# A change to a kernel

A Trainium2 kernel in raw Bass. Each change is traced through the code before it is run; then its result is given, and at the end why.

## The inputs

From the reference program:

~~~python
D_MODEL = 1024
BATCH = 1
SEQ = 256
DEPTH = 2
GRID_W = 64
CTX_LEN = 256
N_HEADS = 8
Q_LORA = 256
KV_LORA = 128
QK_NOPE = 64
QK_ROPE = 32
V_HEAD = 64
ATT_WIDTH = N_HEADS * V_HEAD
ATT_SCALE = (QK_NOPE + QK_ROPE) ** -0.5
ROPE_BASE = 10000.0
Q_BLOCK = 128
FOURIER_WIDTH = 256
POOL_WINDOWS = (2, 4, 8, 16)
POOL_GROUP = 64
POOL_WIDTH = POOL_GROUP * len(POOL_WINDOWS)
N_BRANCH = 3
IN_WIDTH = Q_LORA + KV_LORA + QK_ROPE + FOURIER_WIDTH + POOL_WIDTH + N_BRANCH * D_MODEL
SPLITS = (Q_LORA, Q_LORA + KV_LORA, Q_LORA + KV_LORA + QK_ROPE,
          Q_LORA + KV_LORA + QK_ROPE + FOURIER_WIDTH,
          Q_LORA + KV_LORA + QK_ROPE + FOURIER_WIDTH + POOL_WIDTH)
PEER_HEADS = 8
N_KEYS = 128
N_EXPERTS = N_KEYS * N_KEYS
PEER_QDIM = 256
PEER_TOPK = 16
TOKEN_BLOCK = 128
EPS = 1e-6
DEPTH_2 = 1
HEAD_DIM = 64
ATT_WIDTH_2 = D_MODEL // 2
RWKV_WIDTH = D_MODEL - ATT_WIDTH_2
ATT_HEADS = ATT_WIDTH_2 // HEAD_DIM
RWKV_HEADS = RWKV_WIDTH // HEAD_DIM
AAA_LORA = 64
def setup_inputs(seed=0):
    out = dict(first_inputs(seed))
    for name, value in second_inputs(seed + 1).items():
        if name != "x":
            out[name + "_2"] = value
    return out
def setup_inputs(seed=0):
    import zlib
    import numpy as np
    out = dict(_drawn_inputs(seed))
    spreads = {}
    factors = {'ctx': 3.729,
     'b_mod': 3.685,
     'norm1_g': 5.989,
     'norm2_g': 4.273,
     'b_gate': 8.0,
     'q_norm_g': 8.0,
     'kv_norm_g': 8.0,
     'pool_scale': 7.913,
     'final_g': 2.793,
     'norm1_g_2': 4.937,
     'q_norm_g_2': 8.0,
     'k_norm_g_2': 8.0,
     'w_decay_up_2': 7.856,
     'k_k_2': 5.664,
     'k_a_2': 4.375,
     'lnx_g_2': 8.0,
     'lnx_b_2': 33.274,
     'norm2_g_2': 8.0,
     'peer_w_query_2': 3.573,
     'peer_sub_keys1_2': 3.729,
     'peer_sub_keys2_2': 3.695,
     'peer_u_2': 4.027,
     'peer_v_2': 3.595}
    for name, (base, spread) in spreads.items():
        noise = np.random.default_rng([zlib.crc32(name.encode()), seed]).standard_normal(out[name].shape)
        drawn = base * np.exp(spread * noise) if base else spread * noise
        out[name] = __import__('jax').numpy.asarray(drawn.astype(out[name].dtype))
    for name, factor in factors.items():
        out[name] = (out[name] * factor).astype(out[name].dtype)
    return out
~~~

## The kernel

This version passes the check below. Parts that the changes do not touch are left out, as marked.

~~~python
import math
import numpy as np
import concourse.bass as bass
import concourse.mybir as mybir
from contextlib import ExitStack
F32 = mybir.dt.float32
U32 = mybir.dt.uint32
I32 = mybir.dt.int32
ALU = mybir.AluOpType
ACT = mybir.ActivationFunctionType
AX = mybir.AxisListType.X
M, AD, SU = ALU.mult, ALU.add, ALU.subtract
D = 1024
NEG = -3.0e38
ATT_SCALE = 96 ** -0.5
# ... lines 16 to 61 left out
GROUP0 = ("zeros", "ident", "iota")
GROUP1 = ("cos", "sin", "pool", "rcos", "rsin")
GROUP2 = ("dist", "lcnt", "tri", "msk", "sel", "selT", "hblk")
WIDTH = {"zeros": 16, "ident": 128, "iota": 16, "cos": 512, "sin": 512, "pool": 2048, "rcos": 32, "rsin": 32,
# ... lines 66 to 72 stand in the diff
GK = 16
LAG = GK + 2
NEXT = 128
class Ring:
    def __init__(self, ids):
        self.ids, self.turn = ids, 0
# ... lines 79 to 83 left out
        self.i, self.n, self.at, self.ap = i, n, at, ap
class Mem:
    def __init__(self, arena, *ranges):
        self.arena, self.free = arena, [list(r) for r in ranges]
# ... lines 88 to 103 left out
class Walk:
    def __init__(self, e, K):
        self.e, self.K, self.S = e, K, K.S
        self.got, self.put, self.known, self.latest, self.before = {}, {}, {}, None, None
        self.uses = [0] * 8
        self.rings = {k: Ring(v) for k, v in RINGS.items()}
        self.ring = self.rings["wide"]
        self.slots = {k: Ring(v) for k, v in SLOTS.items()}
# ... lines 112 to 116 left out
    def wait_ge(self, sem, value):
        if value > self.known.get(sem.name, 0):
            self.e.wait_ge(sem, value)
            self.known[sem.name] = value
    def next(self, sem, n=1):
        self.got[sem.name] = self.got.get(sem.name, 0) + n
        return sem, self.got[sem.name]
    def inc(self, sem, n=1):
        self.put[sem.name] = self.put.get(sem.name, 0) + n
        self.before, self.latest = self.latest, (sem, self.put[sem.name])
        return sem, n
# ... lines 128 to 130 left out
        at = self.before if inc else self.latest
# ... lines 132 to 134 left out
        self.K.marks[name] = self.latest
    def bank(self, ring=None):
        ring = ring or self.ring
        i = ring.ids[ring.turn % len(ring.ids)]
        ring.turn += 1
        self.uses[i] += 1
        return Bank(i, self.uses[i], self.K.psum[:, 512 * i:512 * i + 512])
    def vacant(self, b):
        return self.S.free[b.i], b.n - 1
    def full(self, b):
        return self.S.full[b.i], b.n
    def drained(self, b):
        return self.S.free[b.i], b.n
    def fill(self, b):
        self.before, self.latest = self.latest, (self.S.full[b.i], b.n)
        return self.S.full[b.i], 1
    def drain(self, b):
        self.before, self.latest = self.latest, (self.S.free[b.i], b.n)
        return self.S.free[b.i], 1
# ... lines 154 to 163 left out
    def weave(self, front, back, rate, rings=("front", "back"), slots=(None, None), done=()):
        ring, slot = self.ring, self.slot
# ... lines 166 to 195 left out
        self.ring, self.slot = ring, slot
    def at(self, cost, stage):
        for n, said in enumerate(stage):
            self.cost = cost[n] if isinstance(cost, list) else cost
            yield said
    def run(self, stage):
        for _ in stage:
# ... lines 203 to 221 left out
    def units_of(self, n):
        for _ in range(n):
            yield
    def begin(self):
        pass
    def modvec(self, l, at, js):
        yield from self.units_of(len(js))
    def modhalf(self, at, vectors):
        yield from self.units_of(4 * len(vectors) + 2)
# ... lines 231 to 254 left out
    def qkvs(self, l, m, jobs):
        yield from self.latents(l, m, *jobs[0])
        for n, job in enumerate(jobs):
            yield from self.products(l, m, *job)
            if n + 1 < len(jobs):
# ... lines 260 to 266 stand in the diff
        yield from self.units_of(8 * (3 + len(srcs)))
    def gate_first(self, l, MX, ga, ty, AT):
        yield from self.units_of(8)
    def project(self, l, who, MX, ty):
# ... lines 271 to 328 left out
    def main(self):
        K, A, NB = self.K, self.K.A, self.K.NB
        GR, BG, BCR, GR2 = K.GR, K.BG, K.BCR, K.GR2
        area = lambda *ranges: Mem(K.arena, *ranges)
# ... lines 333 to 335 left out
        def temps(mem):
            return dict(qt=mem(768), kt=mem(768), kvt=mem(1024), junk=mem(256), rt=mem(3, 128), CQ=mem(2, 128), CK=mem(128))
        def peer_top(mem):
            m = dict(SV=mem(16, 16), SI=mem(16, 16, dt=U32), SF=mem(16, 16), tmp=mem(4, 128), CA=mem(8, 256),
                     TS=mem(8, 16), TP=mem(8, 16, dt=U32), TI=mem(2, 8, 16, dt=U32), ES=mem(2, 8, 16), s8=mem(8), s8b=mem(8))
# ... lines 341 to 347 stand in the diff
        QT, AFP = m0(8, 256), m0(8, 256)
        AT, FT, PL = AFP[:, 0:4, :], AFP[:, 4:6, :], AFP[:, 6:8, :]
        T0 = BG + 9216
        mx = area((GR2, BG))
        HTx, KTx, VVx = mx(8, 256), mx(8, 256), mx(2, 512)
        def query_costs(q, p, d, g):
            first, pick = 4 * [q] + [p] + 5 * [d], 13 * [g]
# ... lines 355 to 357 left out
        def mix_rest(l, who, HT, HP):
# ... lines 359 to 361 left out
            mem = area((T0, NB))
# ... lines 363 to 368 left out
        def start1():
            self.affine(K.arena[:, T0:T0 + 64], 0, HTx)
            self.affine(K.arena[:, T0:T0 + 64], 1, HTc)
            self.fence()
            for c0, n in ((0, 512), (512, 416)):
                yield from self.tok_major(0, c0, n, lambda i: K.H2[:, i, c0:c0 + n], (HTx, HTc))
            self.fence()
            self.small_weights(0)
            tm = temps(area((T0, NB)))
            yield from self.qkvs(0, tm, [(t, zrow(t), QT if t < 2 else None, (KTx, KTc)[t // 2], (VVx, VVc)[t // 2]) for t in range(4)])
            self.small_done()
            self.fence()
            yield from self.attend(4, att_bufs(area((T0, NB))), QT, [(KTx, VVx), (KTc, VVc)], AT)
            self.fence()
        pm = area((after_c, NB))
        QA, pt, HTp = pm(16, 256), peer_top(pm), pm(8, 256)
        def ctx_mix(queries):
            yield from queries
            yield from self.at(pick_costs(1.2, 0.7, 1.0), self.peer_topk(0, 1, pt, QA))
            self.fence()
            tm = temps(area((T0, NB)))
            self.small_weights(0)
# ... lines 391 to 397 stand in the diff
            yield from self.at(pick_costs(1.2, 0.8, 1.2), self.peer_topk(0, 3, pt, QA))
            self.fence()
        MX, ga = K.arena[:, T0:T0 + 2048].rearrange("p (k n) -> p k n", n=256), K.arena[:, T0 + 2048:T0 + 4096].rearrange("p (k n) -> p k n", n=256)
        L1E = T0 + 4096
        def x_mix():
# ... lines 403 to 417 left out
            mem = area((L1E, NB))
# ... lines 419 to 432 left out
        self.run(self.modvec(0, NB - 2048, [2]))
        self.run(cols(1))
        self.run(self.modvec(0, NB - 2048, [3]))
# ... lines 436 to 442 stand in the diff
        done = self.until(queries, (0, 0))
        self.weave(self.gather([0, 1, 2, 3], tables, gelu, [(0, 0, 5), (0, 0, 5), (0, 1, 5), (0, 1, 5)]),
                   ctx_then_x(queries), RATE0, done=done)
        self.folded(4)
        self.fence()
        self.slot, self.ring = self.slots["three"], self.rings["wide"]
        self.keys_in()
        def x_second():
            yield from self.modulate(1, A["norm1_g"][1], 0, 1, HTx)
            self.fence()
            yield from self.tok_major(1, 256, 160, lambda i: K.H2[:, 2 + i, 256:416], (HTx,))
            self.fence()
            self.small_weights(1)
            tm = temps(area((BG, BG + 2048), (L1E, NB)))
            yield from self.qkvs(1, tm, [(t, zrow(t), None, KTx, VVx) for t in (2, 3)])
            self.small_done()
            self.fence()
            yield from self.attend(4, att_bufs(area((BG, BG + 2048), (L1E, NB))), QT, [(KTc, VVc), (KTx, VVx)], AT)
            self.fence()
            yield from self.gate_first(1, MX, ga, area((L1E, NB))(256), AT)
# ... lines 463 to 469 stand in the diff
        self.run(self.modulate(1, A["norm2_g"][1], 3, 0, HTc))
        self.fence()
        self.slot, self.ring = self.slots["two"], self.rings["back"]
# ... lines 473 to 489 left out
        self.weave(self.gather([0, 1], tables, gelu, [(1, 0, 5), (1, 0, 5)]), queries_then_second(queries), RATE1, done=done)
        self.folded(6)
        self.fence()
        self.slot, self.ring = self.slots["three"], self.rings["wide"]
# ... lines 494 to 509 left out
        self.weave(recur_and_first(), self.attend2(), 2.0, rings=("step", "attend"))
        self.fence()
        self.run(self.first_state())
        for bt in range(4):
            self.weave(self.steps(bt % 2, bt), preps(bt + 1) if bt < 3 else iter(()), 2.25, rings=("step", "prep"))
        self.fence()
        self.ring = self.rings["most"]
        self.run(self.close())
        self.fence()
        self.ring = self.rings["wide"]
# ... lines 520 to 525 left out
        self.slot, self.ring = self.slots["two"], self.rings["back"]
# ... lines 527 to 536 left out
def heads(a, n=64):
    return a.rearrange("p (h n) -> p h n", n=n)
def eight(a):
    return a.unsqueeze(2).to_broadcast([128, 8, 64])
def twice(a):
    return heads(a).unsqueeze(2).to_broadcast([128, 8, 2, 64])
def units4(a):
    return a.rearrange("p (n i) -> p n i", i=128)
# ... lines 545 to 556 left out
class Vector(Walk):
    def tt(self, o, a, b, op, inc=None, free=False):
        if not free:
            self.follow(inc)
        self.e.tensor_tensor(o, a, b, op).then_inc(*(inc or self.inc(self.S.vec)))
    def ts(self, o, a, s1, s2, op0, op1, inc=None, free=False):
        if not free:
            self.follow(inc)
        if s2 is None:
            self.e.tensor_scalar(o, a, s1, None, op0).then_inc(*(inc or self.inc(self.S.vec)))
        else:
            self.e.tensor_scalar(o, a, s1, s2, op0, op1).then_inc(*(inc or self.inc(self.S.vec)))
    def stt(self, o, a, s, b, op0, op1, inc=None, free=False, accum=None):
# ... lines 570 to 572 left out
    def copy(self, o, a, inc=None):
        self.follow(inc)
        self.e.tensor_copy(o, a).then_inc(*(inc or self.inc(self.S.vec)))
    def red(self, o, a, op, inc=None):
        self.follow(inc)
        self.e.tensor_reduce(o, a, AX, op).then_inc(*(inc or self.inc(self.S.vec)))
    def recip(self, o, a, inc=None):
        self.follow(inc)
        self.e.reciprocal(o, a).then_inc(*(inc or self.inc(self.S.vec)))
    def memset(self, o, v, inc=None):
# ... lines 583 to 588 left out
        K, S = self.K, self.S
# ... lines 590 to 592 left out
        self.tt(K.svb, K.svb, K.cv, M, inc=self.inc(S.silu))
# ... lines 594 to 597 left out
        K, S = self.K, self.S
        rs = K.small[:, t:t + 1]
# ... lines 600 to 610 left out
        K = self.K
        c = cols[:, 0:32].rearrange("p (j i w) -> p j i w", i=4, w=2)
        scale = cols[:, 32 + 8 * who:40 + 8 * who]
# ... lines 614 to 617 left out
    def modvec(self, l, at, js):
        K, S = self.K, self.S
        m = 2 if l < 2 else 1
        for j in js:
            bias, md = K.arena[0:m, at + 512 * (j % 2):at + 512 * (j % 2) + 512], K.arena[0:m, at + 1024 + 512 * (j % 2):at + 1536 + 512 * (j % 2)]
            b = self.bank()
            self.wait_ge(*self.full(b))
            self.wait_ge(*self.next(S.bias_in[j % 2], 16))
            stored = self.got.get(S.mod_out[j % 2].name, 0)
            if stored:
                self.wait_ge(S.mod_out[j % 2], stored)
            self.got[S.mod_out[j % 2].name] = stored + 16
            self.tt(md, b.ap[0:m, :], bias, AD, inc=self.drain(b))
            self.mark(("bias", l, j))
            yield
    def modhalf(self, at, vectors):
        K, S = self.K, self.S
        bias, md = K.arena[0:1, at:at + 512], K.arena[0:1, at + 512:at + 1024]
# ... lines 636 to 643 left out
        last = None
        for n in range(len(vectors)):
# ... lines 646 to 649 left out
            last = b
# ... lines 651 to 659 left out
        S = self.S
# ... lines 661 to 665 left out
        K, S = self.K, self.S
# ... lines 667 to 682 left out
    def tok_major(self, l, c0, n, dst, HTs):
        self.load()
        for i in range(2 * len(HTs)):
            b = self.bank()
            if i % 2 == 0:
                self.wait_ge(*self.full(b))
                self.copy(dst(i), b.ap[:, 0:n], inc=self.drain(b))
# ... lines 690 to 693 left out
        K = self.K
# ... lines 695 to 703 left out
        self.tt(x2, r[2], r[0], AD, inc=turned and self.inc(turned))
    def latents(self, l, m, t, z, QT, KT, VV):
        K, S = self.K, self.S
        parts = ([(0, 256)] if QT is not None else []) + ([(256, 128)] if KT is not None else [])
        for c0, w in parts:
            zc, rs = z[:, c0:c0 + w], K.small[:, 8 + c0 // 256:9 + c0 // 256]
# ... lines 710 to 713 left out
    def products(self, l, m, t, z, QT, KT, VV):
        for on, dst, w in ((QT, m["qt"], 384), (KT, m["kvt"], 512)):
            if on is not None:
                for j in range(2):
                    b = self.bank()
                    self.wait_ge(*self.full(b))
                    self.copy(dst[:, w * j:w * j + w], b.ap[:, 0:w], inc=self.drain(b))
                yield
    def turns(self, l, m, t, z, QT, KT, VV):
        S, n = self.S, t % 2
# ... lines 724 to 730 left out
        if KT is not None:
# ... lines 732 to 737 left out
            self.copy(kt3[:, :, 64:96], kr.unsqueeze(1).to_broadcast([128, 8, 32]), inc=self.inc(S.k_ready))
            self.copy(VV[:, n, :].rearrange("p (h c) -> p h c", c=64), kv3[:, :, 64:128])
            for j in range(2):
                self.bank()
# ... lines 742 to 778 stand in the diff
        for f in range(2):
            for c in range(2):
                self.bank()
            yield
        for c in range(2):
            b = self.bank()
            self.wait_ge(*self.full(b))
            self.copy(FT[:, c, :], b.ap[:, 0:256], inc=self.drain(b))
# ... lines 787 to 790 left out
        for g in range(4):
            r = slice(64 * (g % 2), 64 * (g % 2) + 64)
            b = self.bank()
            self.wait_ge(*self.full(b))
            self.ts(PL[r, g // 2, :], b.ap[r, 0:256], K.cols2[r, l, 27 + g // 2:28 + g // 2], None, M, None, inc=self.drain(b))
        yield
    def gates(self, l, srcs, MX, gs, ty, HT):
        for j in range(8):
            self.load()
            first = True
            for i in range(3):
# ... lines 802 to 807 left out
                self.wait_ge(*self.full(b))
                if first:
                    self.tt(MX[:, j, :], gs[i], b.ap[:, 0:256], M, inc=self.drain(b))
                else:
                    self.tt(ty, gs[i], b.ap[:, 0:256], M, inc=self.drain(b))
                    self.tt(MX[:, j, :], MX[:, j, :], ty, AD)
                first = False
                yield
    def gate_first(self, l, MX, ga, ty, AT):
        self.load()
        for j in range(8):
            b = self.bank()
            self.wait_ge(*self.full(b))
            self.tt(ty, ga[:, j, :], b.ap[:, 0:256], M, inc=self.drain(b))
            self.tt(MX[:, j, :], MX[:, j, :], ty, AD)
            yield
    def project(self, l, who, MX, ty):
        n0, g, g_in = self.row()
        self.wait_ge(*g_in)
        for c in range(2):
            self.load()
            for i in range(2):
                b = self.bank()
                self.wait_ge(*self.full(b))
                self.tt(ty, b.ap, g[:, 512 * c:512 * c + 512], M, inc=self.drain(b))
# ... lines 833 to 845 left out
    def peer_first(self, t, m, blk):
        S = self.S
        b = self.bank()
        yield
        self.wait_ge(*self.full(b))
# ... lines 851 to 854 left out
    def top16(self, v, ix, src, tmp, b=None):
        e, S, n = self.e, self.S, len(v)
# ... lines 857 to 877 left out
        for j in range(n):
            self.wait_ge(*step[j])
            last = b is not None and j == n - 1
# ... lines 881 to 883 left out
        K, S = self.K, self.S
# ... lines 885 to 926 left out
        K, S = self.K, self.S
# ... lines 928 to 971 left out
        K, S = self.K, self.S
# ... lines 973 to 983 left out
        K, S = self.K, self.S
        self.held = (n0, self.gr, g_in), (n1, sc, sc_in), (n2, self.sh, sh_in) = self.row(), self.row(), self.row()
# ... lines 986 to 998 left out
        K, S = self.K, self.S
        x, h, rs = K.XR[:, t, :], K.H2[:, t, :], K.small[:, t:t + 1]
        self.norm_scale(rs, D)
        self.stt(x, x, rs, K.final_g, M, M, inc=self.inc(S.final_x))
# ... lines 1003 to 1005 left out
        self.tt(h, h, self.sh, AD, inc=self.inc(S.modulated))
# ... lines 1007 to 1020 left out
        K = self.K
# ... lines 1022 to 1035 left out
        K, S = self.K, self.S
        ss, mx, nm, rs = K.small[:, 0:8], K.small[:, 8:16], K.small[:, 16:24], K.small[:, 24:32]
# ... lines 1038 to 1053 left out
        inner, out = Ring(self.ring.ids[:-1]), Ring(self.ring.ids[-1:])
        def scores(t, h):
            b = self.bank(inner)
            bi = K.BI[:, h % 2, :]
            if h > 1 or t:
                self.wait_ge(S.prob2, 8 * t + h - 1)
            self.stt(bi, K.dist[:, t, :], 2.0 ** -(h + 1), K.lcnt[:, t, :], M, AD)
            yield
            self.wait_ge(*self.full(b))
            self.stt(bi, b.ap[:, 0:256], 0.125, bi, M, AD, inc=self.drain(b))
            self.red(mx[:, h:h + 1], bi, ALU.max)
            self.ts(nm[:, h:h + 1], mx[:, h:h + 1], -1.0, None, M, None, inc=self.inc(S.row_max))
            yield
            yield
        def values(t, h):
            self.bank(inner)
            yield
            yield
            yield
# ... lines 1073 to 1085 left out
        K, S = self.K, self.S
# ... lines 1087 to 1139 left out
        K, S = self.K, self.S
# ... lines 1141 to 1151 left out
        self.tt(Q, K.ident.unsqueeze(1).to_broadcast([128, 4, 128]), Mt, SU, inc=self.inc(S.inverse0))
# ... lines 1153 to 1179 left out
        self.tt(Q, Q, units4(b.ap), SU, inc=self.drain(b))
# ... lines 1181 to 1184 left out
        self.memset(self.K.ST, 0.0, inc=self.inc(self.S.state))
        yield
    def steps(self, bf, bt):
        K, S = self.K, self.S
# ... lines 1189 to 1205 left out
        K, S = self.K, self.S
# ... lines 1207 to 1226 left out
class Tensor(Walk):
    zs, rows_of, latent_of = {}, {}, {}
    def mm(self, o, l, r, start, stop):
        return self.e.matmul(o, l, r, start=start, stop=stop)
    def turn4(self, b, src, fill=True):
        n = len(src)
        for i, (o, x) in enumerate(src):
            ins = self.e.transpose(o, x, self.K.ident)
            if i == n - 1 and fill:
                ins.then_inc(*self.fill(b))
# ... lines 1237 to 1242 left out
    def modvec(self, l, at, js):
        K = self.K
        m, c0 = (2, 0) if l < 2 else (1, 2)
        for j in js:
            s = self.load()
            w = s.ap.rearrange("p (k n) -> p k n", n=512)
            b = self.bank()
            self.wait_ge(*s.at)
            self.wait_ge(*self.vacant(b))
            for k in range(8):
                i = self.mm(b.ap[0:m, :], K.svb[:, k, c0:c0 + m], w[:, k, :], k == 0, k == 7)
            i.then_inc(*self.fill(b))
            self.rows_of[j] = b
            self.mark(("w", s.i, s.n))
            yield
    def modhalf(self, at, vectors):
        K, S = self.K, self.S
# ... lines 1260 to 1277 left out
        K, S = self.K, self.S
# ... lines 1279 to 1284 left out
    def modcols(self, at, cols, j):
        K = self.K
# ... lines 1287 to 1290 left out
        for i in range(4):
            ins = self.mm(b.ap[:, 2 * i:2 * i + 2], md[:, 128 * i:128 * i + 128], K.ident[0:2, 0:2], True, True)
# ... lines 1293 to 1295 left out
        K, S = self.K, self.S
# ... lines 1297 to 1307 left out
    def tok_major(self, l, c0, n, dst, HTs):
# ... lines 1309 to 1311 left out
        for i in range(2 * len(HTs)):
            HT = HTs[i // 2]
            b = self.bank()
            self.wait_ge(*self.vacant(b))
            for k in range(8):
                ins = self.mm(b.ap[:, 0:n], HT[:, k, 128 * (i % 2):128 * (i % 2) + 128], w[:, k, 0:n], k == 0, k == 7)
            ins.then_inc(*self.fill(b))
# ... lines 1319 to 1330 left out
        S = self.S
        parts = ([(0, 2)] if QT is not None else []) + ([(256, 1)] if KT is not None else [])
        for c0, nk in parts:
# ... lines 1334 to 1339 left out
    def products(self, l, m, t, z, QT, KT, VV):
        sq = self.sq
        if QT is not None:
            self.wait_ge(*self.drained(self.latent_of[0]))
            for j in range(2):
# ... lines 1345 to 1348 left out
                i.then_inc(*self.fill(bj))
            self.queries_in = bj
            yield
        if KT is not None:
            self.wait_ge(*self.drained(self.latent_of[256]))
            for j in range(2):
                bj = self.bank()
                self.wait_ge(*self.vacant(bj))
                self.mm(bj.ap, m["CK"], sq.ukv[:, 512 * j:512 * j + 512], True, True).then_inc(*self.fill(bj))
            yield
    def turns(self, l, m, t, z, QT, KT, VV):
        S = self.S
# ... lines 1361 to 1371 left out
        if KT is not None:
            kt3 = m["kt"].rearrange("p (h c) -> p h c", c=96)
            self.wait_ge(*self.next(S.k_ready))
            for j in range(2):
                bj = self.bank()
                self.wait_ge(*self.vacant(bj))
# ... lines 1378 to 1422 stand in the diff
        turned = []
        for f, km in enumerate((K.kcos, K.ksin)):
            for c in range(2):
# ... lines 1426 to 1429 left out
                i.then_inc(*self.fill(b))
# ... lines 1431 to 1434 left out
        for c in range(2):
# ... lines 1436 to 1442 left out
            i.then_inc(*self.fill(b))
            yield
        pooled = []
        for g in range(4):
# ... lines 1447 to 1450 left out
            i.then_inc(*self.fill(b))
            pooled.append(b)
            yield
        for g in range(4):
# ... lines 1455 to 1458 left out
            self.mm(b.ap[r, 0:256], sq.grp[:, g, :], pz[:, g, :], True, True).then_inc(*self.fill(b))
        self.small_done()
        yield
    def gates(self, l, srcs, MX, gs, ty, HT):
        for j in range(8):
            s = self.load()
            self.wait_ge(*s.at)
            for i in range(3):
# ... lines 1467 to 1469 left out
                for k in range(8):
                    ins = self.mm(b.ap[:, 0:256], wg[:, k, :], HT[:, k, :], k == 0, k == 7)
                ins.then_inc(*self.fill(b))
# ... lines 1473 to 1477 left out
                nk = BRANCH[i][1]
                o = (3584, 3072, 3328)[i]
                wy = s.ap[:, o:o + 128 * nk].rearrange("p (k n) -> p k n", n=128)
                for k in range(nk):
                    ins = self.mm(b.ap[:, 0:256], wy[:, k, :], srcs[i][:, k, :], k == 0, k == nk - 1)
                ins.then_inc(*self.fill(b))
# ... lines 1484 to 1486 left out
    def gate_first(self, l, MX, ga, ty, AT):
# ... lines 1488 to 1490 left out
        for j in range(8):
# ... lines 1492 to 1495 left out
            i.then_inc(*self.fill(b))
# ... lines 1497 to 1499 left out
    def project(self, l, who, MX, ty):
        self.row()
        for c in range(2):
# ... lines 1503 to 1505 left out
            for i in range(2):
                b = self.bank()
                self.wait_ge(*self.vacant(b))
                for k in range(8):
                    ins = self.mm(b.ap, MX[:, k, 128 * i:128 * i + 128], w[:, k, :], k == 0, k == 7)
# ... lines 1511 to 1515 left out
        S = self.S
# ... lines 1517 to 1534 left out
        K = self.K
# ... lines 1536 to 1544 left out
        for _ in range(5):
# ... lines 1546 to 1548 left out
        for _ in range(ha, hb, 4):
            for _ in range(5):
                yield
        for _ in range(6):
# ... lines 1553 to 1559 left out
        K, S = self.K, self.S
# ... lines 1561 to 1583 left out
        for _ in range(3):
            self.row()
    def second_norm(self, t):
        K, S = self.K, self.S
# ... lines 1588 to 1597 left out
        K = self.K
# ... lines 1599 to 1614 left out
        K = self.K
# ... lines 1616 to 1632 left out
        K, S = self.K, self.S
# ... lines 1634 to 1642 left out
        inner, out = Ring(self.ring.ids[:-1]), Ring(self.ring.ids[-1:])
        def scores(t, h):
            b = self.bank(inner)
            self.wait_ge(*self.vacant(b))
            self.mm(b.ap[:, 0:256], K.QT2[0:64, h, 128 * t:128 * t + 128], K.KT2[0:64, h, :], True, True).then_inc(*self.fill(b))
            yield
            yield
            yield
        def values(t, h, ab):
            b = self.bank(inner)
            self.wait_ge(S.prob2, 8 * t + h + 1)
            self.wait_ge(*self.vacant(b))
            self.turn4(b, [(b.ap[:, 128 * i:128 * i + 128], K.PB2[h % 2][:, 128 * i:128 * i + 128]) for i in range(2)])
            yield
            yield
            self.wait_ge(*self.drained(b))
            for i in range(2):
                ins = self.mm(ab.ap[:, 64 * h:64 * h + 64], K.PT2[h % 2][:, 128 * i:128 * i + 128], K.Z2[:, i, 1024 + 64 * h:1088 + 64 * h], i == 0, i == 1)
            if h == 7:
                ins.then_inc(*self.fill(ab))
            yield
# ... lines 1664 to 1673 left out
        K, S = self.K, self.S
# ... lines 1675 to 1713 left out
        K, S = self.K, self.S
# ... lines 1715 to 1778 left out
        prod(K.AR, Q, rows=pr)
# ... lines 1780 to 1786 left out
        K, S = self.K, self.S
# ... lines 1788 to 1829 left out
        K, S = self.K, self.S
# ... lines 1831 to 1841 left out
        K, S = self.K, self.S
# ... lines 1843 to 1849 left out
class Scalar(Walk):
    def act(self, o, i, f, inc=None, scale=1.0, bias=0.0, accum=None, free=False):
        if not free:
            self.follow(inc)
        self.e.activation(o, i, f, bias=bias, scale=scale, accum_out=accum).then_inc(*(inc or self.inc(self.S.act)))
    def evict(self, b, o, i, scale=1.0):
        self.wait_ge(*self.full(b))
        self.act(o, i, ACT.Copy, scale=scale, inc=self.drain(b))
    def fence(self):
        K, S = self.K, self.S
        self.act(K.token_s, K.token_s2, ACT.Copy, inc=self.inc(S.fence_scalar))
# ... lines 1861 to 1875 left out
        K, S = self.K, self.S
# ... lines 1877 to 1883 left out
        self.act(K.svb, K.cv, ACT.Sigmoid, inc=self.inc(S.silu_sig))
        self.wait_ge(*self.next(S.x_in, 16 * 5))
    def tables(self):
        K, S = self.K, self.S
# ... lines 1888 to 1892 left out
        K, S = self.K, self.S
# ... lines 1894 to 1901 left out
    def modvec(self, l, at, js):
        K, S = self.K, self.S
        m = 2 if l < 2 else 1
        for j in js:
            md = K.arena[0:m, at + 1024 + 512 * (j % 2):at + 1536 + 512 * (j % 2)]
            b = self.bank()
            self.wait_ge(*self.drained(b))
            latest = self.latest
            self.e.dma_start(K.modd[2 * l:2 * l + m, 512 * j:512 * j + 512], md).then_inc(*self.inc(S.mod_out[j % 2], 16))
            self.latest = latest
            yield
    def modhalf(self, at, vectors):
        K, S = self.K, self.S
# ... lines 1915 to 1920 left out
        last = None
        for n in range(len(vectors)):
# ... lines 1923 to 1927 left out
            last = b
# ... lines 1929 to 1934 left out
        S = self.S
        self.act(junk, x, ACT.Square, accum=o, inc=self.inc(S.norm_squares))
        self.wait_ge(*self.next(S.norm_mean))
        self.act(o, o, ACT.Sqrt, inc=self.inc(S.norm_root))
# ... lines 1939 to 1944 left out
        K, S = self.K, self.S
# ... lines 1946 to 1963 left out
    def latents(self, l, m, t, z, QT, KT, VV):
        K = self.K
        parts = ([(0, 256, 24, 2)] if QT is not None else []) + ([(256, 128, 26, 1)] if KT is not None else [])
        for c0, w, col, nk in parts:
            self.norm_scale(z[:, c0:c0 + w], K.small[:, 8 + c0 // 256:9 + c0 // 256], m["junk"][:, 0:w])
            b = self.bank()
            self.wait_ge(*self.full(b))
            for k in range(nk):
                o = m["CQ"][:, k, :] if nk == 2 else m["CK"]
                self.act(o, b.ap[:, 128 * k:128 * k + 128], ACT.Copy, scale=K.cols2[:, l, col + k:col + k + 1],
                         inc=self.drain(b) if k == nk - 1 else None)
# ... lines 1975 to 1981 left out
    def turns(self, l, m, t, z, QT, KT, VV):
        n = t % 2
        for dst in (QT, KT):
            if dst is not None:
                for j in range(2):
                    b = self.bank()
                    self.evict(b, dst[0:96, 4 * j:4 * j + 4, 128 * n:128 * n + 128], b.ap[0:96, :].rearrange("p (i n) -> p i n", n=128))
# ... lines 1989 to 2020 stand in the diff
            for c in range(2):
                b = self.bank()
                self.evict(b, cz[:, f, c, :], b.ap[:, 0:256], scale=1.0 if f == 0 else -1.0)
# ... lines 2024 to 2034 left out
    def gates(self, l, srcs, MX, gs, ty, HT):
        K = self.K
        used = [None] * 3
        for j in range(8):
            self.load()
            for i in range(3):
                b = self.bank()
                self.wait_ge(*self.full(b))
# ... lines 2043 to 2045 left out
                self.act(g_, b.ap[:, 0:256], ACT.Sigmoid, bias=K.cols2[:, l, 8 * i + j:8 * i + j + 1], inc=self.drain(b))
# ... lines 2047 to 2078 left out
        for _ in range(6):
            yield
    def peer_pick(self, t, ha, hb):
        K, S = self.K, self.S
        for _ in range(1 + 5 * len(range(ha, hb, 4)) + 6):
            yield
        gt = K.GT[:, t, 16 * ha:16 * hb].rearrange("p (h k) -> p h k", k=16)
        self.wait_ge(*self.next(S.gate_shift))
        self.act(gt, gt, ACT.Exp, inc=self.inc(S.gate_exp))
# ... lines 2088 to 2093 left out
        K, S = self.K, self.S
# ... lines 2095 to 2124 left out
        K, S = self.K, self.S
# ... lines 2126 to 2131 left out
    def second_norm(self, t):
        K, S = self.K, self.S
        x, h, rs = K.XR[:, t, :], K.H2[:, t, :], K.small[:, t:t + 1]
# ... lines 2135 to 2151 left out
        for _ in range(4):
# ... lines 2153 to 2155 left out
        K, S = self.K, self.S
        ss, nm, rs = K.small[:, 0:8], K.small[:, 16:24], K.small[:, 24:32]
# ... lines 2158 to 2166 left out
        def scores(t, h):
            self.bank(inner)
            yield
            yield
            self.wait_ge(*self.next(S.row_max))
            self.act(K.PB2[h % 2], K.BI[:, h % 2, :], ACT.Exp, bias=nm[:, h:h + 1], accum=rs[:, h:h + 1], inc=self.inc(S.prob2))
            yield
        def values(t, h):
            b = self.bank(inner)
            yield
            self.evict(b, K.PT2[h % 2], b.ap[:, 0:256])
            yield
            yield
# ... lines 2180 to 2288 left out
class Pool(Walk):
    def modhalf(self, at, vectors):
        K, A, S = self.K, self.K.A, self.S
        self.settled()
        for n, (l, j) in enumerate(vectors):
            cs = slice(512 * j, 512 * j + 512)
            rows = (A["w_mod"][l] if l < 2 else A["ada_w_2"][0])[:, cs].rearrange("(p k) n -> p k n", k=8)
            biases = A["b_mod"][l:l + 1, :] if l < 2 else A["ada_b_2"][0:1, :]
            for half in range(2):
                self.halves_in += 1
                if self.halves_in > 2:
                    self.wait_ge(*K.marks["sums", self.halves_in - 2])
                self.e.dma_start(K.wbuf[2][:, 2048 * half:2048 * half + 2048].rearrange("p (k n) -> p k n", n=512),
                                 rows[:, 4 * half:4 * half + 4, :]).then_inc(S.sums_in[half], 16)
            if n:
                self.wait_ge(*K.marks["sum bias", n - 1])
            self.e.dma_start(K.arena[0:1, at:at + 512], biases[0, cs].partition_broadcast(1)).then_inc(S.sum_bias, 16)
            yield from self.units_of(4)
        yield from self.units_of(2)
# ... lines 2308 to 2335 left out
class Sync(Walk):
# ... lines 2337 to 2348 left out
    def modvec(self, l, at, js):
        K, A, S = self.K, self.K.A, self.S
        m = 2 if l < 2 else 1
        src = A["w_mod"][l] if l < 2 else A["ada_w_2"][0]
        biases = A["b_mod"][l:l + 1, :] if l < 2 else A["ada_b_2"][0:1, :]
        if l:
            self.settled()
        for j in js:
            cs = slice(512 * j, 512 * j + 512)
            if j > 1:
                self.wait_ge(*K.marks["bias", l, j - 2])
            self.e.dma_start(K.arena[0:m, at + 512 * (j % 2):at + 512 * (j % 2) + 512],
                             biases[0, cs].partition_broadcast(m)).then_inc(S.bias_in[j % 2], 16)
            self.fetch(self.load(), lambda a: a.rearrange("p (k n) -> p k n", n=512), src[:, cs].rearrange("(p k) n -> p k n", k=8))
            yield
# ... lines 2364 to 2366 left out
    def small_weights(self, l):
        A = self.K.A
# ... lines 2369 to 2391 left out
    def second_consts(self):
        K, A, S = self.K, self.K.A, self.S
# ... lines 2394 to 2398 left out
    def second_mu(self):
        K, A, S = self.K, self.K.A, self.S
# ... lines 2401 to 2414 left out
    def second_rows(self):
        K, A, S = self.K, self.K.A, self.S
# ... lines 2417 to 2434 left out
def memory(nc, ctx, K):
    K.NB = NB = 53200
    K.arena = arena = ctx.enter_context(nc.sbuf_tensor("arena", [128, NB], F32))
# ... lines 2438 to 2502 left out
    ab = GR + 4096
# ... lines 2504 to 2525 left out
def semaphores(nc, ctx):
    S = Sems()
    one = lambda name: ctx.enter_context(nc.semaphore(name))
# ... lines 2529 to 2532 left out
    S.const_in, S.silu_sig, S.silu, S.x_in = one("const_in"), one("silu_sig"), one("silu"), one("x_in")
    S.sums_in, S.sum_bias, S.half_read = several("sums_in", 2), one("sum_bias"), one("half_read")
    S.bias_in, S.mod_out = several("bias_in", 2), several("mod_out", 2)
# ... lines 2536 to 2542 stand in the diff
    S.sum_read, S.tile_done, S.keys_in = one("sum_read"), one("tile_done"), one("keys_in")
    S.full, S.free = several("full", 8), several("free", 8)
    S.mu_in, S.second_in, S.rows_in, S.final_in, S.final_x = one("mu_in"), one("second_in"), one("rows_in"), one("final_in"), one("final_x")
# ... lines 2546 to 2551 left out
def program(nc, A, out, dbg):
    with ExitStack() as ctx:
# ... lines 2554 to 2559 left out
        def _(eng):
            Vector(eng, K).main()
        @block.tensor
        def _(eng):
            Tensor(eng, K).main()
        @block.scalar
        def _(eng):
            Scalar(eng, K).main()
        @block.gpsimd
        def _(eng):
            Pool(eng, K).main()
        @block.sync
        def _(eng):
# ... lines 2573 to 2602 left out
def build(nc, arrays, debug=None):
    A = {k: nc.dram_tensor("in_" + k, a.shape, mybir.dt.from_np(a.dtype), kind="ExternalInput").ap()
# ... lines 2605 to 2618 left out
~~~

## The check

Each version is built for the chip and then run in the instruction-level simulator with its race detector on. The run must end, and the outputs must be finite and agree with the reference within bounds. A version can fail by a data race, a semaphore race, a deadlock, NaN or inf, wrong values, a read of memory that it has not written, or a refusal by the build. The simulator fills memory that was never written with NaN and refuses most reads of bytes that still belong to an earlier tile.

## Change 1, to the kernel above

~~~diff
--- before.py
+++ after.py
@@ -66,7 +66,7 @@
          "dist": 512, "lcnt": 512, "tri": 512, "msk": 1024, "sel": 512, "selT": 512, "hblk": 8}
 RINGS = {"wide": [0, 1, 2, 3, 4, 5, 6, 7], "front": [0, 1, 2, 3], "back": [4, 5, 6, 7],
          "attend": [3, 4, 5, 6], "prep": [3, 4, 5], "step": [0, 1, 2],
-         "most": [0, 1, 2, 3, 4, 5], "few": [6, 7]}
+         "most": [0, 1, 2, 3, 4, 5], "five": [0, 1, 2, 3, 4], "few": [6, 7], "last": [5, 6, 7]}
 SLOTS = {"three": [0, 1, 2], "two": [0, 1], "third": [2]}
 BRANCH = (("w_oa", 4), ("w_ob", 2), ("w_oc", 2))
 ND = NU = 4
@@ -260,7 +260,10 @@
                 yield from self.latents(l, m, *jobs[n + 1])
             yield from self.turns(l, m, *job)
     def attend(self, nk, bufs, QT, kvs, AT):
-        yield from self.units_of(82)
+        yield from self.units_of(38)
+    def attend_rings(self):
+        ids = self.ring.ids
+        return Ring(ids[:2]), Ring(ids[2:-1]), Ring(ids[-1:])
     def spread(self, l, PL, FT, z, cz, pz):
         yield from self.units_of(9)
     def gates(self, l, srcs, MX, gs, ty, HT):
@@ -341,7 +344,7 @@
             m["TF"] = m["tmp"][:, 0:2, :].rearrange("p s (h k) -> p s h k", k=16)
             return m
         def att_bufs(mem):
-            return [mem(512) for _ in range(2)], [mem(512) for _ in range(2)], mem(512)
+            return [mem(4, 256) for _ in range(2)], [mem(512) for _ in range(3)]
         m0 = area((BG, NB))
         HTc, KTc, VVc = m0(8, 256), m0(8, 256), m0(2, 512)
         after_c = BG + 5120
@@ -391,7 +394,7 @@
             yield from self.at(1.4, self.qkvs(0, tm, [(t, zrow(t), QT, None, None) for t in (2, 3)]))
             self.small_done()
             self.fence()
-            yield from self.at(0.45, self.attend(2, att_bufs(area((T0, NB))), QT, [(KTc, VVc)], AT))
+            yield from self.at(0.97, self.attend(2, att_bufs(area((T0, NB))), QT, [(KTc, VVc)], AT))
             self.fence()
             yield from mix_rest(0, 1, HTc, HTc)
             yield from self.at(query_costs(2.8, 1.0, 0.8, 0.6), self.peer_q(0, 2, pt, HTc, QA))
@@ -436,7 +439,7 @@
         self.run(cols(2))
         self.run(cols(3))
         self.tables_there()
-        self.weave(start1(), self.modvec(0, NB - 2048, range(4, 12)), 0.13, slots=("two", "third"))
+        self.weave(start1(), self.modvec(0, NB - 2048, range(4, 12)), 0.2, rings=("five", "last"), slots=("two", "third"))
         self.run(mix_rest(0, 0, HTx, HTp))
         self.slot, self.ring = self.slots["two"], self.rings["back"]
         queries = self.at(query_costs(3.2, 1.2, 0.7, 0.5), self.peer_q(0, 0, pt, HTp, QA))
@@ -463,7 +466,7 @@
             self.fence()
             yield from self.project(1, 0, MX, area((L1E, NB))(512))
         vectors = [(2, j) for j in range(12)]
-        self.weave(x_second(), self.modhalf(K.H2R, vectors), 0.55, rings=("most", "few"), slots=("two", "third"))
+        self.weave(x_second(), self.modhalf(K.H2R, vectors), 0.85, rings=("most", "few"), slots=("two", "third"))
         self.fence()
         pm = area((BG + 2048, NB))
         QA, pt = pm(16, 256), peer_top(pm)
@@ -742,37 +745,37 @@
             yield
     def attend(self, nk, bufs, QT, kvs, AT):
         K, S = self.K, self.S
-        rs, nm, mx = K.small[:, 16:24], K.small[:, 24:32], K.small[:, 32:40]
-        PB, PT, at = bufs
-        inner, out = Ring(self.ring.ids[:-1]), Ring(self.ring.ids[-1:])
-        def scores(t, h):
-            b = self.bank(inner)
-            yield
+        rs, nm, mx = K.small[:, 16:32], K.small[:, 32:36], K.small[:, 36:40]
+        PT, PB = bufs
+        first, second, out = self.attend_rings()
+        for s in range(19):
+            if s < 16:
+                b, k = self.bank(first), s % 4
+                self.wait_ge(*self.full(b))
+                self.red(mx[:, k:k + 1], b.ap[:, 0:128 * nk], ALU.max)
+                self.ts(nm[:, k:k + 1], mx[:, k:k + 1], -ATT_SCALE, None, M, None, inc=self.inc(S.row_max))
+                yield
+            if s % 4 == 2 and s > 2:
+                if s % 8 == 6:
+                    ab = self.bank(out)
+                yield
+            if 2 <= s < 18:
+                bt = self.bank(second)
+                if s % 2 == 0:
+                    self.wait_ge(*self.full(bt))
+                    self.copy(PT[(s - 2) // 2 % 2][:, 0:nk, 0:128], bt.ap[:, 0:128 * nk].rearrange("p (i n) -> p i n", n=128), inc=self.drain(bt))
+                yield
+        self.wait_ge(*self.drained(b))
+        self.wait_ge(*self.full(bt))
+        self.recip(rs, rs)
+        for t in range(2):
+            self.copy(heads(PB[t]), eight(rs[:, 8 * t:8 * t + 8]), inc=self.inc(S.shares))
+        self.wait_ge(*self.drained(ab))
+        for t in range(2):
+            b = self.bank(first)
             self.wait_ge(*self.full(b))
-            self.red(mx[:, h:h + 1], b.ap[:, 0:128 * nk], ALU.max)
-            self.ts(nm[:, h:h + 1], mx[:, h:h + 1], -ATT_SCALE, None, M, None, inc=self.inc(S.row_max))
-            yield
-            yield
-            return b
-        def values(t, h):
-            b = self.bank(inner)
-            yield
-            if h % 2 == 0:
-                self.wait_ge(*self.full(b))
-                self.copy(PT[h % 2][:, 0:128 * nk], b.ap[:, 0:128 * nk], inc=self.drain(b))
-            yield
-        for t in range(2):
-            ab = self.bank(out)
-            for h in range(9):
-                if h < 8:
-                    bs = yield from scores(t, h)
-                if h > 0:
-                    yield from values(t, h - 1)
-            self.wait_ge(*self.full(ab))
-            self.wait_ge(*self.drained(bs))
-            self.recip(rs, rs)
-            self.tt(heads(at), heads(ab.ap), eight(rs), M, inc=self.drain(ab))
-            b = self.bank(inner)
+            at = AT[:, :, 128 * t:128 * t + 128]
+            self.tt(at, at, units4(b.ap), M, inc=self.drain(b))
             yield
     def spread(self, l, PL, FT, z, cz, pz):
         K = self.K
@@ -1378,45 +1381,46 @@
                 self.turn4(bj, [(bj.ap[0:96, 128 * i:128 * i + 128], kt3[:, 4 * j + i, :]) for i in range(4)])
             yield
     def attend(self, nk, bufs, QT, kvs, AT):
-        PB, PT, at = bufs
-        inner, out = Ring(self.ring.ids[:-1]), Ring(self.ring.ids[-1:])
-        def scores(t, h):
-            b = self.bank(inner)
+        PT, PB = bufs
+        first, second, out = self.attend_rings()
+        made = {}
+        for s in range(19):
+            if s < 16:
+                h, t = s // 2, s % 2
+                b = made[s] = self.bank(first)
+                self.wait_ge(*self.vacant(b))
+                for i, (KT, _) in enumerate(kvs):
+                    ins = self.mm(b.ap[:, 256 * i:256 * i + 256], QT[0:96, h, 128 * t:128 * t + 128], KT[0:96, h, :], True, True)
+                ins.then_inc(*self.fill(b))
+                yield
+            if s % 4 == 2 and s > 2:
+                p = (s - 6) // 4
+                if p % 2 == 0:
+                    ab = self.bank(out)
+                    self.wait_ge(*self.vacant(ab))
+                self.wait_ge(*self.drained(bt))
+                for i in range(nk):
+                    for e in range(2):
+                        h = 2 * p + e
+                        ins = self.mm(ab.ap[64 * e:64 * e + 64, 256 * (p % 2):256 * (p % 2) + 256], kvs[i // 2][1][:, i % 2, 64 * h:64 * h + 64],
+                                      PT[e][:, i, :], i == 0, i == nk - 1)
+                if p % 2 == 1:
+                    ins.then_inc(*self.fill(ab))
+                yield
+            if 2 <= s < 18:
+                was = bt if s > 2 else None
+                bt = self.bank(second)
+                self.wait_ge(*self.drained(made[s - 2]))
+                self.wait_ge(*self.vacant(bt))
+                if s == 17:
+                    self.wait_ge(*self.drained(was))
+                self.turn4(bt, [(bt.ap[:, 128 * i:128 * i + 128], PB[(s - 2) % 3][:, 128 * i:128 * i + 128]) for i in range(nk)])
+                yield
+        for t in range(2):
+            b = self.bank(first)
+            self.wait_ge(*self.next(self.S.shares))
             self.wait_ge(*self.vacant(b))
-            for i, (KT, _) in enumerate(kvs):
-                ins = self.mm(b.ap[:, 256 * i:256 * i + 256], QT[0:96, h, 128 * t:128 * t + 128], KT[0:96, h, :], True, True)
-            ins.then_inc(*self.fill(b))
-            yield
-            yield
-            yield
-            return b
-        def values(t, h, bs, ab):
-            b = self.bank(inner)
-            self.wait_ge(*self.drained(bs))
-            self.wait_ge(*self.vacant(b))
-            self.turn4(b, [(b.ap[:, 128 * i:128 * i + 128], PB[h % 2][:, 128 * i:128 * i + 128]) for i in range(nk)])
-            yield
-            yield
-            self.wait_ge(*self.drained(b))
-            for i in range(nk):
-                VV = kvs[i // 2][1]
-                ins = self.mm(ab.ap[:, 64 * h:64 * h + 64], PT[h % 2][:, 128 * i:128 * i + 128], VV[:, i % 2, 64 * h:64 * h + 64], i == 0, i == nk - 1)
-            if h == 7:
-                ins.then_inc(*self.fill(ab))
-        for t in range(2):
-            ab = self.bank(out)
-            self.wait_ge(*self.vacant(ab))
-            was = None
-            for h in range(9):
-                if h < 8:
-                    bs = yield from scores(t, h)
-                if h > 0:
-                    yield from values(t, h - 1, was, ab)
-                was = bs
-            self.wait_ge(*self.drained(ab))
-            b = self.bank(inner)
-            self.wait_ge(*self.vacant(b))
-            self.turn4(b, [(b.ap[:, 128 * i:128 * i + 128], at[:, 128 * i:128 * i + 128]) for i in range(4)])
+            self.turn4(b, [(b.ap[:, 128 * i:128 * i + 128], PB[t][:, 128 * i:128 * i + 128]) for i in range(4)])
             yield
     def spread(self, l, PL, FT, z, cz, pz):
         K, sq = self.K, self.sq
@@ -1989,32 +1993,34 @@
                 yield
     def attend(self, nk, bufs, QT, kvs, AT):
         K, S = self.K, self.S
-        rs, nm = K.small[:, 16:24], K.small[:, 24:32]
-        PB, PT, at = bufs
-        inner, out = Ring(self.ring.ids[:-1]), Ring(self.ring.ids[-1:])
-        def scores(t, h):
-            b = self.bank(inner)
-            yield
-            yield
-            self.wait_ge(*self.next(S.row_max))
-            self.act(PB[h % 2][:, 0:128 * nk], b.ap[:, 0:128 * nk], ACT.Exp, scale=ATT_SCALE, bias=nm[:, h:h + 1],
-                     accum=rs[:, h:h + 1], inc=self.drain(b))
-            yield
-        def values(t, h):
-            b = self.bank(inner)
-            yield
-            if h % 2 == 1:
-                self.evict(b, PT[h % 2][:, 0:128 * nk], b.ap[:, 0:128 * nk])
-            yield
+        rs, nm = K.small[:, 16:32], K.small[:, 32:36]
+        PT, PB = bufs
+        first, second, out = self.attend_rings()
+        held = None
+        for s in range(19):
+            if s < 16:
+                held = self.bank(first)
+                yield
+            if s % 4 == 2 and s > 2:
+                if s % 8 == 6:
+                    ab = self.bank(out)
+                else:
+                    q = (s - 10) // 8
+                    self.evict(ab, AT[:, 2 * q:2 * q + 2, :], ab.ap.rearrange("p (i n) -> p i n", n=256))
+                yield
+            if 2 <= s < 18:
+                bt = self.bank(second)
+                if s % 2 == 1:
+                    self.evict(bt, PT[(s - 2) // 2 % 2][:, 0:nk, 128:256], bt.ap[:, 0:128 * nk].rearrange("p (i n) -> p i n", n=128))
+            if s < 16:
+                h, t = s // 2, s % 2
+                self.wait_ge(*self.next(S.row_max))
+                self.act(PB[s % 3][:, 0:128 * nk], held.ap[:, 0:128 * nk], ACT.Exp, scale=ATT_SCALE, bias=nm[:, s % 4:s % 4 + 1],
+                         accum=rs[:, 8 * t + h:8 * t + h + 1], inc=self.drain(held))
+            if 2 <= s < 18:
+                yield
         for t in range(2):
-            self.bank(out)
-            for h in range(9):
-                if h < 8:
-                    yield from scores(t, h)
-                if h > 0:
-                    yield from values(t, h - 1)
-            b = self.bank(inner)
-            self.evict(b, AT[:, :, 128 * t:128 * t + 128], b.ap.rearrange("p (i n) -> p i n", n=128))
+            self.bank(first)
             yield
     def spread(self, l, PL, FT, z, cz, pz):
         for f in range(2):
@@ -2536,7 +2542,7 @@
     S.norm_squares, S.norm_mean, S.norm_root = one("norm_squares"), one("norm_mean"), one("norm_root")
     S.row, S.w = several("row", 4), several("w", 3)
     S.modulated, S.latent, S.q_turned, S.k_ready = one("modulated"), one("latent"), one("q_turned"), one("k_ready")
-    S.row_max, S.gate_shift, S.gate_exp, S.routed = one("row_max"), one("gate_shift"), one("gate_exp"), one("routed")
+    S.row_max, S.shares, S.gate_shift, S.gate_exp, S.routed = one("row_max"), one("shares"), one("gate_shift"), one("gate_exp"), one("routed")
     S.row_in_psum, S.down, S.activated, S.weighted = one("row_in_psum"), one("down"), one("activated"), one("weighted")
     S.down_in, S.up_in = several("down_in", ND), several("up_in", NU)
     S.diagonal, S.up_vector, S.up_tensor = one("diagonal"), one("up_vector"), one("up_tensor")
~~~

### Trace

1. The hunks, in order.
- `RINGS` gains `"five": [0,1,2,3,4]` and `"last": [5,6,7]`.
- `Walk.attend` now claims 38 units, and `attend_rings` splits a ring into first two, middle, last.
- `att_bufs` gives two [4,256] `PT` and three [512] `PB`, with no `at`.
- The `ctx_mix` cost becomes 0.97. The `start1` weave takes rings five/last at 0.2, and the `x_second` rate becomes 0.85.
- Vector's attend: row maxima, the even `PT` copies, reciprocal, shares and the final multiply.
- Tensor's attend: scores, transposes, value products written already transposed, transposes of the shares.
- Scalar's attend: exponentials, the odd `PT` evictions, `AT` evictions.
- A new semaphore `shares`.

2. Unit counts. Scores give s=0..15, 16 units. Value products come at s=6, 10, 14, 18, 4 units. Transposes at s=2..17 give 16, and the tail 2. The sum is 38 on Tensor and Vector. Scalar yields once for `held`, once at each product step and once after the exponential for 2<=s<18, plus 2, also 38. `units_of(38)` agrees.

3. Bank bookkeeping. "five" gives first [0,1], second [2,3], out [4]. "most" gives [0,1], [2,3,4], [5]. "back" gives [4,5], [6], [7]. Each engine takes 16+2 banks from first, 16 from second and 2 from out (s=6, 14), in the same order per ring. Score banks are drained once by Scalar's `act`, second banks by Vector at even s and Scalar at odd s, out by Scalar at s=10 and 18, and the two tail banks by Vector's `tt`. Every use has one fill and one drain. In the `start1` weave "last" holds 5,6,7, disjoint from "five".

4. Can the engines deadlock? Tensor scores(s) need exp(s-2), which Scalar issues in its step s-2. Transpose(s) needs that same exp. Scalar's eviction at odd s needs transpose(s), whose source exp(s-2) is already issued. At s=10 Scalar waits for the fill of `ab`; Tensor's product there needs only the eviction at s=9 and Vector's earlier work. At s=14 the out bank waits for the eviction at s=10. No cycle appears.

5. `PB` reuse. Exp(s) overwrites `PB[s % 3]`, last read by the transpose of item s-3 in step s-1. Exp(s) waits for `row_max`, which needs the fill of scores(s), issued on Tensor after transpose(s-1). The Trainium skill's TensorE page says matmuls start and complete in program order, so this reuse is ordered. `nm` has four columns: Vector rewrites column k at s+4 only after the fill of scores(s+4), which needed exp(s+2). That closes too.

6. The value product. The output is `ab.ap[64*e:64*e+64, 256*(p%2):...]`, with K=128, M=64, N=256. The two e groups are open together but sit in quadrants 0-1 and 2-3, and the skill's PSUM page makes accumulation groups in different quadrants independent. At p odd, `start` clears bits but not the finished columns of p even. Feature 128p+64e+d lands in `AT` chunk p, partition 64e+d, the layout expected. The values come out right if `PT` is ready.

7. Is `PT` ready at s=6? The product reads `PT[0]` and `PT[1]`, all 256 columns, so it needs items 0..3, transposed at s=2,3,4,5:
- s=2: item 0, Vector copies to PT[0][..0:128]
- s=3: item 1, Scalar to PT[0][..128:256]
- s=4: item 2, Vector to PT[1][..0:128]
- s=5: item 3, Scalar to PT[1][..128:256]

Before the product Tensor says `self.wait_ge(*self.drained(bt))`, with `bt` from s=5, Scalar's eviction. That covers Scalar's writes. Vector's copy at s=4 signals `free` of its own bank.

8. Does any other Tensor wait cover that copy? With "five", s=4 uses bank 2 and s=5 bank 3. `vacant(bt)` at s=5 concerns bank 3, that is s=3. Bank 2's next `vacant` is at s=6, after the product in program order. Scores(6) wait for exp(4), and exp(4) waits for `row_max` of item 4, which Vector issues before its copy at s=4. Row_max of item 5 comes after the copy, but outside Vector only exp(5) waits for it, and Scalar issues exp(5) after the eviction of s=5. Scores(7), the first to wait for exp(5), follow the product. Within `attend` itself, the chain into Scalar's eviction at s=5 is exp(4) plus transpose(5), and neither includes the copy.

9. The guard in the code: `if s == 17: self.wait_ge(*self.drained(was))`. It closes exactly this hole for the last product at s=18, where `was` is s=16. For s=5, 9 and 13 the guard is not taken. A middle trip, s=10: it needs Vector's copies at s=6 and s=8. The copy at s=6 precedes row_max(7), hence exp(7) and scores(9). The copy at s=8 is uncovered in the same way.

10. Could the ring shape hide it? In "back", second is [6] alone, so `vacant` at s=5 is the drain of s=4 and `ctx_mix` is ordered. In "most" s=4 takes bank 4 and s=5 bank 2, so the hole stays. The woven `modvec` in `start1` makes Tensor wait on Vector drains now and then, but it has only 8 units. The first attend, nk=4 on "five", is therefore exposed.

11. The tail. Vector waits for `drained(b)` (exp 15) before `recip(rs, rs)`, and for `full(bt)` (transpose 17) before overwriting `PB[0]` and `PB[1]`. `shares` is counted per t by Tensor. `drained(ab)` covers both `AT` evictions, as the second is later on Scalar. The multiply takes one PSUM input, which is legal. The `rs` columns 16:32 and `nm`/`mx` 32:40 do not overlap.

12. Space: buffers grow from 2560 to 3584 words, and in `x_second` the two `PT` of 1024 fill the BG piece exactly. No sign of refusal; the lines of `Mem` are left out.

13. Weighing: the values are right on likely timings, since Vector's copy usually ends before Scalar's later eviction. Yet nothing orders Vector's write of `PT[1][:, :, 0:128]` at s=4 with Tensor's read at s=6 in the "five" and "most" rings. A detector that follows semaphore order should report it first in `start1`. The remaining doubt is whether the detector sees orders that only timing provides. The forecast is a data race.

Verdict before the run: it fails with a data race (chance of passing: 27 in 100).

### Result

The version failed with a data race.

~~~text
RaceCondition: Single-core race (core 0)
READ(arena) without proper synchronization with prior op WRITE(arena) which is DVE instruction #143, but this READ is only synchronized with DVE instructions through #142.
Prior Instruction I-428 : DVE TensorCopy wait:S[row_max]>=9 out=[dt.float32@arena_set+47970:[[53200, 128], [256, 4], [1, 128]]] in=[dt.float32@ps_set+1024:[[4096, 128], [1, 512]]]  update:S[free2]++1
Current Instruction I-9445 :  PE Matmult out=[dt.float32@ps_set+264448:[[4096, 64], [1, 256]]] in=[dt.float32@arena_set+47970:[[53200, 128], [1, 256]], dt.float32@arena_set+36386:[[53200, 128], [1, 64]]] start_tensor_calc=True stop_tensor_calc=False tile_size=(128, 64) tile_position=(0, 64) 
~~~

## Trying a fix

Step 9 found this for s=8. In the message, `row_max` at 9 and `free2` mark the DVE `TensorCopy` (#143) of s=8 into `PT[1]` at 47970; the PE `Matmult` at partition 64 is s=10, e=1. Tensor's guard on `was` must precede every product, not only s=18.

~~~diff
--- before.py
+++ after.py
@@ -1413,5 +1413,5 @@
                 self.wait_ge(*self.drained(made[s - 2]))
                 self.wait_ge(*self.vacant(bt))
-                if s == 17:
+                if s % 4 == 1:
                     self.wait_ge(*self.drained(was))
                 self.turn4(bt, [(bt.ap[:, 128 * i:128 * i + 128], PB[(s - 2) % 3][:, 128 * i:128 * i + 128]) for i in range(nk)])
~~~

At s=5, 9, 13 and 17 Tensor now waits for Vector's even copy, and `drained(bt)` still covers Scalar's odd eviction, so all four products are ordered after both writers. The copy needs only transpose(s-1) and scores already issued, so no cycle arises. Bank counts and space are unchanged. The "most" ring gets the same cure, and "back" already had that wait. The remaining risk is a later fault, in the tail or the woven parts, that this race hid. Chance of passing: 87 in 100.

The patched version passed the check.

The simulator reported no race on any of the four product trips. Only the trip at s=10 had been reported before, and the trip at s=18 was guarded already. The patched version was not run on a chip. "must precede every product" is too broad: with "back", whose second ring is [6], `vacant(bt)` already supplies that wait. At s=5, 9 and 13 the patch also holds that step's transposes until Vector's copy is done, which the product's read does not need. A wait on `was` beside `drained(bt)`, before the product, would order the read alone. The cure in "most" was not tested alone.

## Why change 1 failed

The rule is from the Trainium skill's architecture overview: engines run in parallel and synchronize only through semaphores, so a wait on Scalar's increment orders Vector's write only if Scalar was itself ordered after that write, and here it was not. Before change 1, Tensor waited `drained(b)` on each head's own transpose bank, which named whichever engine had drained it. A chip could feed the matmul stale `PT` values.

The trace in hindsight. The forecast was right. Steps 7 and 8 decided it, and step 9 extended the missing order to the copy at s=8, which is the reported pair.

Step 13 is false in its place: it forecasts the first report for "Vector's write of `PT[1][:, :, 0:128]` at s=4 with Tensor's read at s=6". The report came for the write at s=8 and the read at s=10. Why s=6 was not reported is not shown. Scalar's `self.wait_ge(*self.drained(b))` in a woven `modvec` unit could have ordered that pair, but the lines of `weave` that place the units are left out.

The doubt in step 13 did not save the version: the likely timing that it names was no substitute for a semaphore. The output in bank 4 fits only the "five" ring, so the report comes from `start1`. The exposure in "most" was not run separately. Step 12 left `Mem` open; the build accepted the space, and the patched version passed with it.

To carry over. When a read comes to take in buffers filled by two engines, list each writer and, for each ring, find the wait, direct or through a chain of waits, that puts its write before the read. A guard placed on one trip only shows which wait the other trips may lack.
